# A change to a kernel

A Trainium2 kernel in Tile. Each change is traced through the code before it is run; then its result is given, and at the end why.

## The inputs

From the reference program:

~~~python
D_MODEL = 1024
BATCH = 1
SEQ = 1024
DEPTH = 1
A_HEADS = D_MODEL // 128
A_HEAD_DIM = 64
A_WIDTH = A_HEADS * A_HEAD_DIM
A_PATTERNS = ((128, 1), (512, 4), (2048, 16))
BLK = 128
NEG = -1e30
B_HEADS = D_MODEL // 256
B_EXPAND = 128
B_HEAD_V = 128
B_WIDTH_K = B_HEADS * B_EXPAND
B_WIDTH = B_HEADS * B_HEAD_V
B_CHUNK = 64
FFN_HIDDEN = ((8 * D_MODEL // 3 + 255) // 256) * 256
PLE_DIM = 256
EPS = 1e-6
IN_SIZES = (A_WIDTH, A_WIDTH, A_WIDTH,
            B_WIDTH_K, B_WIDTH_K, B_WIDTH, B_WIDTH,
            D_MODEL, D_MODEL)
IN_TOTAL = sum(IN_SIZES)
IN_SPLITS = [int(s) for s in np.cumsum(IN_SIZES)[:-1]]
kernel_name = "hybrid_dilated_attn_hgrn2_gated_merge"
_first_inputs = setup_inputs
_narrow_inputs = setup_inputs
_drawn_inputs = setup_inputs
def setup_inputs(seed: int = 0) -> dict:
    key = jax.random.key(seed)
    ks = jax.random.split(key, 20)
    nrm = lambda k, shape, fan_in: jax.random.normal(k, shape, jnp.float32) * (fan_in ** -0.5)
    gain = lambda k, shape: 1.0 + 0.01 * jax.random.normal(k, shape, jnp.float32)
    return {
        "x": jax.random.normal(ks[0], (BATCH, SEQ, D_MODEL), jnp.float32),
        "p": jax.random.normal(ks[1], (DEPTH, BATCH, SEQ, PLE_DIM), jnp.float32),
        "norm_mix": gain(ks[2], (DEPTH, D_MODEL)),
        "w_in": nrm(ks[3], (DEPTH, D_MODEL, IN_TOTAL), D_MODEL),
        "hg_lb": 0.1 * jax.random.normal(ks[4], (DEPTH + 1, B_WIDTH_K), jnp.float32),
        "hg_norm": gain(ks[5], (DEPTH, B_HEAD_V)),
        "w_a_up": nrm(ks[6], (DEPTH, A_WIDTH, D_MODEL), A_WIDTH),
        "w_b_up": nrm(ks[7], (DEPTH, B_WIDTH, D_MODEL), B_WIDTH),
        "w_out": nrm(ks[8], (DEPTH, D_MODEL, D_MODEL), D_MODEL),
        "norm_ffn": gain(ks[9], (DEPTH, D_MODEL)),
        "w_gu": nrm(ks[10], (DEPTH, D_MODEL, 2 * FFN_HIDDEN), D_MODEL),
        "w_down": nrm(ks[11], (DEPTH, FFN_HIDDEN, D_MODEL), FFN_HIDDEN),
        "norm_ple": gain(ks[12], (DEPTH, D_MODEL)),
        "w_pe": nrm(ks[13], (DEPTH, PLE_DIM, D_MODEL), PLE_DIM),
        "w_pg": nrm(ks[14], (DEPTH, D_MODEL, D_MODEL), D_MODEL),
        "norm_final": gain(ks[15], (D_MODEL,)),
    }
def setup_inputs(seed=0):
    import zlib
    import numpy as np
    out = dict(_first_inputs(seed))
    spreads = {}
    factors = {}
    for name, (base, spread) in spreads.items():
        noise = np.random.default_rng([zlib.crc32(name.encode()), seed]).standard_normal(out[name].shape)
        drawn = base * np.exp(spread * noise) if base else spread * noise
        out[name] = __import__('jax').numpy.asarray(drawn.astype(out[name].dtype))
    for name, factor in factors.items():
        out[name] = (out[name] * factor).astype(out[name].dtype)
    return out
def setup_inputs(seed=0):
    out = dict(_narrow_inputs(seed))
    wider = {'norm_mix': 8.82, 'hg_norm': 12.0, 'norm_ffn': 9.75, 'norm_ple': 12.0, 'norm_final': 6.44}
    for name, times in wider.items():
        mean = out[name].mean()
        out[name] = (mean + times * (out[name] - mean)).astype(out[name].dtype)
    return out
def setup_inputs(seed=0):
    import zlib
    import numpy as np
    out = dict(_drawn_inputs(seed))
    spreads = {}
    factors = {'norm_ple': 3.035}
    for name, (base, spread) in spreads.items():
        noise = np.random.default_rng([zlib.crc32(name.encode()), seed]).standard_normal(out[name].shape)
        drawn = base * np.exp(spread * noise) if base else spread * noise
        out[name] = __import__('jax').numpy.asarray(drawn.astype(out[name].dtype))
    for name, factor in factors.items():
        out[name] = (out[name] * factor).astype(out[name].dtype)
    return out
~~~

## The kernel

This version passes the check below.

~~~python
import math
from collections import deque
from contextlib import ExitStack
from itertools import islice
import numpy as np
import concourse.bass as bass
import concourse.tile as tile
from concourse import mybir
from concourse._compat import with_exitstack
F32 = mybir.dt.float32
F32R = mybir.dt.float32r
U8 = mybir.dt.uint8
AF = mybir.ActivationFunctionType
ALU = mybir.AluOpType
PSUM = bass.MemoryType.PSUM
DRAM = bass.MemoryType.DRAM
P = 128
S = 1024
D = 1024
KD = D // P
NTOK = S // P
AW = 512
NPAIR = 4
HB = 4
FH = 2816
NF = FH // P
LEFT_AHEAD = 5
GROUPS = (4, 6, 6, 6)
KORDER = (0, 4, 1, 5, 2, 6, 3, 7)
WARM = 12
FILL_A, SCALE_A = (2, 2, 2, 0), (1.2, 1.2, 1.2, 1.2)
FILL_B, SCALE_B = (2, 0, 2, 8), (2.5, 2.5, 2.5, 2.5)
EPS = 1e-6
LEVELS = (64, 32, 16, 8, 4, 2, 1)
V_MIX, V_FFN, V_PLE, V_FIN, V_LB0, V_LB1, V_HGN = 0, 8, 16, 24, 32, 36, 40
NVEC = 41
class Ring:
    count = 0
    def __init__(self, pool, tags):
        self.pool, self.tags, self.n = pool, list(tags), 0
    def next(self, shape, dtype, name):
        tag = self.tags[self.n % len(self.tags)]
        self.n += 1
        Ring.count += 1
        return self.pool.tile(list(shape), dtype, tag=tag, name=f"{name}_{Ring.count}")
class Filler:
    def __init__(self):
        self.queue, self.credit = deque(), 0.0
    def add(self, gen):
        self.queue.append(gen)
        return gen
    def step(self):
        gen = self.queue[0]
        try:
            return next(gen)
        except StopIteration:
            self.queue.popleft()
            return 0.0
    def run(self, us):
        self.credit += us
        while self.queue and self.credit > 0:
            self.credit -= self.step()
        if not self.queue:
            self.credit = 0.0
    def finish(self, gen=None):
        while self.queue if gen is None else gen in self.queue:
            self.step()
    def along(self, chain, scale):
        for us in chain:
            self.run(us * scale)
def drain(gen):
    for _ in gen:
        pass
@with_exitstack
def block_kernel(ctx: ExitStack, tc: tile.TileContext, a: dict, out: bass.AP):
    nc = tc.nc
    pe, dve, act, pool = nc.tensor, nc.vector, nc.scalar, nc.gpsimd
    cp = ctx.enter_context(tc.tile_pool(name="cp", bufs=1))
    sm = ctx.enter_context(tc.tile_pool(name="sm", bufs=8))
    sb = ctx.enter_context(tc.tile_pool(name="sb", bufs=1))
    ps = ctx.enter_context(tc.tile_pool(name="ps", bufs=1, space=PSUM))
    dr = ctx.enter_context(tc.tile_pool(name="dr", bufs=1, space=DRAM))
    def ring(ids):
        return Ring(sb, [f"s{i}" for i in ids])
    def half_ring(ids):
        return Ring(sb, [f"h{i}" for i in ids])
    def pring(*tags):
        return Ring(ps, tags)
    ident = cp.tile([P, P], F32, name="ident")
    ones = cp.tile([P, P], F32, name="ones")
    lmask = cp.tile([P, len(LEVELS), P // 2], U8, name="lmask")
    vec = cp.tile([P, NVEC], F32, name="vec")
    eps = cp.tile([P, 1], F32, name="eps")
    dve.memset(ones, 1.0)
    dve.memset(eps, EPS)
    def f32(t):
        return t.bitcast(F32)
    RAW, HI, LO = ring(range(0, 3)), ring(range(3, 6)), ring(range(6, 9))
    def weight(src, shape, hi_ring=None, lo_ring=None):
        raw = RAW.next(shape, F32, "wr")
        nc.sync.dma_start(raw, src)
        hi = (hi_ring or HI).next(shape, F32R, "wh")
        lo = (lo_ring or LO).next(shape, F32R, "wl")
        pool.tensor_scalar(hi, raw, 1.0, 0.0, ALU.mult, ALU.add)
        dve.tensor_sub(lo, raw, f32(hi))
        return hi, lo
    def weight_parts(src, shape):
        raw, hi, lo = RAW.next(shape, F32, "wr"), HI.next(shape, F32R, "wh"), LO.next(shape, F32R, "wl")
        def part(j):
            ks = slice(4 * j, 4 * j + 4)
            nc.sync.dma_start(raw[:, ks], src[:, ks])
            pool.tensor_scalar(hi[:, ks], raw[:, ks], 1.0, 0.0, ALU.mult, ALU.add)
            dve.tensor_sub(lo[:, ks], raw[:, ks], f32(hi)[:, ks])
        return (hi, lo), part
    def gemm_steps(dst, w, x, c0, n, ks):
        hi, lo = w
        for k in ks:
            xh, xl = x[k]
            pe.matmul(dst, hi[:, k, :], xh[:, c0 : c0 + n], start=(k == ks[0]), stop=False)
            pe.matmul(dst, hi[:, k, :], xl[:, c0 : c0 + n], start=False, stop=False)
            pe.matmul(dst, lo[:, k, :], xh[:, c0 : c0 + n], start=False, stop=(k == ks[-1]))
            yield 3 * 0.214 * n / 512
    def gemm(*args):
        drain(gemm_steps(*args))
    def newton(y, acc, tmp):
        dve.tensor_mul(tmp, y, y)
        dve.scalar_tensor_tensor(tmp, tmp, -0.5, acc, op0=ALU.mult, op1=ALU.mult)
        dve.scalar_tensor_tensor(y, tmp, 1.5, y, op0=ALU.add, op1=ALU.mult)
    def rstd_rep(dst, sq, bank, inv, t1, t2, first=True):
        pe.matmul(bank, ones, sq, start=first, stop=True)
        act.activation(dst, bank, AF.Abs_reciprocal_sqrt, bias=eps, scale=inv)
        act.activation(t1, bank, AF.Identity, bias=eps, scale=inv)
        newton(dst, t1, t2)
    def split_gain(src, gcol, hi, lo):
        act.activation(hi, src, AF.Identity, scale=vec[:, gcol : gcol + 1])
        dve.scalar_tensor_tensor(lo, src, vec[:, gcol : gcol + 1], f32(hi), op0=ALU.mult, op1=ALU.subtract)
    H = ring(range(9, 25))
    SQ = ring([48])
    MS = pring("pt0", "pt1")
    TMP = ring([37, 38])
    w_q0, part_q = weight_parts(a["w_in"][0], [P, KD, P])
    w_k0, part_k = weight_parts(a["w_in"][1], [P, KD, P])
    XR, SQT = ring(range(25, 33)), ring(range(33, 37))
    halves = [slice(0, 512), slice(512, 1024)]
    xg = []
    sqs = SQ.next([P, S], F32, "sqs")
    nc.scalar.dma_start(vec, a["vec"])
    scratch = cp.tile([P, 1], F32, name="scratch")
    act.activation(scratch, eps, AF.Square)
    warm = MS.next([P, 512], F32, "warm")
    for _ in range(WARM):
        pe.matmul(warm[:, :P], ones, ones, start=True, stop=True)
    for k in range(KD):
        xr = XR.next([P, S], F32, "xr")
        h, l = H.next([P, S], F32R, "xh"), H.next([P, S], F32R, "xl")
        for c, cs in enumerate(halves if k == 0 else [slice(0, S)]):
            nc.sync.dma_start(xr[:, cs], a["xT"][k][:, cs])
            if k == 0 and c == 0:
                part_q(0)
            split_gain(xr[:, cs], V_MIX + k, h[:, cs], l[:, cs])
        xg.append((h, l))
        if k in (0, 1, 2):
            (lambda: part_k(0), lambda: part_q(1), lambda: part_k(1))[k]()
        if k == 0:
            act.activation(sqs, xr, AF.Square)
        else:
            sq = SQT.next([P, S], F32, "sq")
            act.activation(sq, xr, AF.Square)
            (pool if k % 2 else dve).tensor_add(sqs, sqs, sq)
    nc.sync.dma_start(ident, a["ident"])
    lm = ring([45]).next([P, len(LEVELS), P // 2], F32, "lm")
    nc.sync.dma_start(lm, a["lmask"])
    dve.tensor_copy(lmask, lm)
    NB = ring([47]).next([P, S], F32, "nb")
    nc.sync.dma_start(NB, a["nb"])
    RS = ring([46])
    rs = RS.next([P, S], F32, "rs")
    t1, t2 = TMP.next([P, S], F32, "t"), TMP.next([P, S], F32, "t")
    for c in range(2):
        cs = slice(c * 512, c * 512 + 512)
        rstd_rep(rs[:, cs], sqs[:, cs], MS.next([P, 512], F32, "ms"), 1.0 / D, t1[:, cs], t2[:, cs])
    bank = MS.next([P, 512], F32, "ms")
    for t in range(NTOK):
        pe.matmul(bank[:, t : t + 1], sqs[:, t * P : (t + 1) * P], ones[:, 0:1], start=True, stop=True)
    rn = cp.tile([P, NTOK], F32, name="rn")
    rna = cp.tile([P, NTOK], F32, name="rna")
    rnb = cp.tile([P, NTOK], F32, name="rnb")
    act.activation(rn, bank[:, :NTOK], AF.Abs_reciprocal_sqrt, bias=eps, scale=1.0 / D)
    act.activation(rna, bank[:, :NTOK], AF.Identity, bias=eps, scale=1.0 / D)
    newton(rn, rna, rnb)
    MM = pring("b0", "b1", "b2", "sp", "ov")
    QK, VR, PR, PT = ring(range(25, 37)), ring(range(37, 41)), ring(range(41, 45)), ring([45, 48])
    EV, OT = half_ring([0, 1, 2]), half_ring([3])
    ya_dram = dr.tile([NPAIR, P, S], F32, name="ya_dram")
    yb_dram = dr.tile([HB, P, S], F32, name="yb_dram")
    sg_dram = dr.tile([16, P, S], F32, name="sg_dram")
    def proj_chunk(dst, w, c, scale=None):
        cs = slice(c * 512, c * 512 + 512)
        b = MM.next([P, 512], F32, "mm")
        yield from gemm_steps(b, w, xg, c * 512, 512, range(KD))
        if scale is None:
            dve.tensor_mul(dst, b, rs[:, cs])
        else:
            dve.scalar_tensor_tensor(dst, b, scale, rs[:, cs], op0=ALU.mult, op1=ALU.mult)
    def qk_gemm(p, res, wq=None, wk=None):
        halves = [(slice(64 * h, 64 * h + 64), slice(64 - 64 * h, 128 - 64 * h)) for h in range(2)]
        wq = wq or weight(a["w_in"][2 * p], [P, KD, P])
        wk = wk or weight(a["w_in"][2 * p + 1], [P, KD, P])
        qs = [QK.next([P, S], F32R, "q") for _ in halves]
        ks = [(QK.next([P, S], F32R, "kh"), QK.next([P, S], F32R, "kl")) for _ in halves]
        for c in range(2):
            cs = slice(c * 512, c * 512 + 512)
            ev = EV.next([P, 512], F32, "ev")
            yield from proj_chunk(ev, wq, c, -0.125)
            for q, (s_, o_) in zip(qs, halves):
                act.copy(q[s_, cs], ev[s_])
                pool.tensor_sub(q[o_, cs], ev[s_], f32(q)[s_, cs])
        for c in range(2):
            cs = slice(c * 512, c * 512 + 512)
            ev = EV.next([P, 512], F32, "ev")
            yield from proj_chunk(ev, wk, c)
            for (kh, kl), (s_, o_) in zip(ks, halves):
                act.copy(kh[s_, cs], ev[s_])
                act.copy(kh[o_, cs], ev[s_])
                pool.tensor_sub(kl[s_, cs], ev[s_], f32(kh)[s_, cs])
                pool.tensor_scalar(kl[o_, cs], f32(kl)[s_, cs], 1.0, 0.0, ALU.mult, ALU.add)
        res += [[q, kh, kl] for q, (kh, kl) in zip(qs, ks)]
    def nat_gemm(b, wts, t):
        ts_ = slice(t * P, (t + 1) * P)
        for k in range(KD):
            hi, lo = wts[k // 4]
            xh, xl = xg[k]
            pe.matmul(b, xh[:, ts_], hi[:, k % 4, :], start=(k == 0), stop=False)
            pe.matmul(b, xh[:, ts_], lo[:, k % 4, :], start=False, stop=False)
            pe.matmul(b, xl[:, ts_], hi[:, k % 4, :], start=False, stop=(k == KD - 1))
            yield 3 * 0.107
    def v_gemm(half, vs):
        wts = [weight(a["w_v"][half, j], [P, 4, 256]) for j in range(2)]
        for t in range(NTOK):
            if t % 2 == 0:
                vs.append(VR.next([P, 2, 4, 2, 64], F32R, "v"))
            v = vs[-1]
            b = MM.next([P, 512], F32, "mm")[:, :256]
            yield from nat_gemm(b, wts, t)
            bv = b.rearrange("p (h d) -> p h d", h=4)
            r = rn[:, t : t + 1]
            act.activation(v[:, t % 2, :, 0, :], bv, AF.Identity, scale=r)
            dve.scalar_tensor_tensor(
                v[:, t % 2, :, 1, :], bv, r, f32(v)[:, t % 2, :, 0, :], op0=ALU.mult, op1=ALU.subtract
            )
    def gate_gemm(j):
        w = weight(a["w_in"][20 + j], [P, KD, P])
        for c in range(2):
            ev = EV.next([P, 512], F32, "gt")
            yield from proj_chunk(ev, w, c)
            nc.sync.dma_start(sg_dram[(j % 2) * 8 + j // 2][:, c * 512 : c * 512 + 512], ev)
    SEG = {1: (256,), 2: (256,), 3: (384,), 4: (512,), 5: (512, 256), 6: (512, 256), 7: (512, 384), 8: (512, 512)}
    def attend(p, h, qk, vs):
        q, kh, kl = qk
        hh = (2 * p + h) % 4
        s_, o_ = slice(64 * h, 64 * h + 64), slice(64 - 64 * h, 128 - 64 * h)
        for g in range(2):
            rows = []
            for i in range(4 * g, 4 * g + 4):
                n = (i + 1) * P
                sp = ps.tile([P, S], F32, tag="sp", name=f"sp{p}{h}{i}")
                k0 = 0
                for w in SEG[i + 1]:
                    ks = slice(k0, k0 + w)
                    pe.matmul(sp[:, ks], q[:, i * P : i * P + P], kh[:, ks], start=True, stop=False)
                    pe.matmul(sp[:, ks], q[:, i * P : i * P + P], kl[:, ks], start=False, stop=True)
                    k0 += w
                pr = PR.next([P, S], F32, "p")
                m = sm.tile([P, 1], F32, tag="m", name="m")
                den = sm.tile([P, 1], F32, tag="den", name="den")
                rd = sm.tile([P, 1], F32, tag="rd", name="rd")
                dve.tensor_tensor_reduce(
                    out=pr[:, :n], in0=sp[:, :n], in1=NB[:, S - n :], op0=ALU.add, op1=ALU.min,
                    scale=1.0, scalar=3e38, accum_out=m,
                )
                act.activation(pr[:, :n], pr[:, :n], AF.Exp, bias=m, scale=-1.0, accum_out=den)
                dve.reciprocal(rd, den)
                pool.tensor_scalar(pr[:, :n], pr[:, :n], rd, 0.0, ALU.mult, ALU.add)
                rows.append(pr)
                yield 0.4 + 0.9 * (i + 1) / 8
            yield 2.0
            ov = ps.tile([P, 512], F32, tag="ov", name=f"ov{p}{h}{g}")
            nj = 4 * g + 4
            def pv(j, c0, pth):
                lv = vs[j // 2][:, j % 2, hh].rearrange("p a d -> p (a d)")
                pe.matmul(ov[:, c0:], lv, pth[:, 0, c0:], start=(j == 0), stop=False)
                pe.matmul(ov[:, c0:], lv, pth[:, 1, c0:], start=False, stop=(j == nj - 1))
            behind = None
            for j in range(nj):
                i0 = max(0, j - 4 * g)
                pt = ps.tile([P, 512], F32, tag=f"pt{j % 2}", name=f"pt{p}{h}{g}{j}")
                for i in range(i0, 4):
                    pe.transpose(pt[:, i * P : (i + 1) * P], rows[i][:, j * P : (j + 1) * P], ident)
                c0 = i0 * P
                pth = PT.next([P, 2, 512], F32R, "pt")
                act.copy(pth[:, 0, c0:], pt[:, c0:])
                dve.tensor_sub(pth[:, 1, c0:], pt[:, c0:], f32(pth)[:, 0, c0:])
                yield 0.6
                if behind:
                    pv(*behind)
                behind = (j, c0, pth)
            yield 0.8
            pv(*behind)
            ot = OT.next([P, 512], F32, "ot")
            act.copy(ot[s_], ov[o_])
            dve.tensor_add(ot[s_], ov[s_], ot[s_])
            nc.sync.dma_start(ya_dram[p][s_, g * 512 : g * 512 + 512], ot[s_])
    HP = pring("sp", "pt0", "pt1", "ov")
    VN = ring(range(25, 29))
    FR, QR, GR, KR = ring([29, 30]), ring([31, 32]), ring([33, 34]), ring([35, 47])
    ER, AR = ring([38, 39, 40]), ring([41])
    QE, KE, KN, ST = ring([42]), ring([43]), ring([44]), ring([45])
    N1, N2, N3 = ring([48]), ring([36]), ring([37])
    lb, oml = cp.tile([P, HB], F32, name="lb"), cp.tile([P, HB], F32, name="oml")
    e0, e1 = cp.tile([P, HB], F32, name="e0"), cp.tile([P, HB], F32, name="e1")
    l0, l1 = vec[:, V_LB0 : V_LB0 + HB], vec[:, V_LB1 : V_LB1 + HB]
    dve.tensor_max(lb, l0, l1)
    dve.tensor_sub(e0, l0, lb)
    dve.tensor_sub(e1, l1, lb)
    act.activation(e0, e0, AF.Exp)
    act.activation(e1, e1, AF.Exp)
    dve.tensor_add(e1, e0, e1)
    dve.reciprocal(e1, e1)
    dve.tensor_mul(lb, e0, e1)
    dve.tensor_scalar(oml, lb, -1.0, 1.0, ALU.mult, ALU.add)
    def ib_gemm(half, vn):
        wts = [weight(a["w_ib"][half, j], [P, 4, 256]) for j in range(2)]
        vn += [VN.next([P, 4, 256], F32, "vn") for _ in range(2)]
        for t in range(NTOK):
            b = MM.next([P, 512], F32, "mm")[:, :256]
            yield from nat_gemm(b, wts, t)
            act.activation(vn[t // 4][:, t % 4, :], b, AF.Identity, scale=rn[:, t : t + 1])
    def hg_proj(hd, res):
        f, q, g = FR.next([P, S], F32, "f"), QR.next([P, S], F32, "qb"), GR.next([P, S], F32, "gb")
        for j, t in enumerate((f, g, q)):
            w = weight(a["w_in"][8 + 3 * hd + j], [P, KD, P])
            for c in range(2):
                yield from proj_chunk(t[:, c * 512 : c * 512 + 512], w, c)
            if j == 0:
                act.activation(f, f, AF.Sigmoid)
                pool.tensor_scalar(f, f, oml[:, hd : hd + 1], lb[:, hd : hd + 1], ALU.mult, ALU.add)
                k = KR.next([P, S], F32, "kb")
                pool.tensor_scalar(k, f, -1.0, 1.0, ALU.mult, ALU.add)
            if j == 1:
                sg = N3.next([P, S], F32, "sg")
                act.activation(sg, g, AF.Sigmoid)
                pool.tensor_mul(g, g, sg)
                act.activation(f, f, AF.Ln)
                for c in range(NTOK):
                    cs = slice(c * P, (c + 1) * P)
                    dve.tensor_tensor_scan(f[:, cs], ones, f[:, cs], 0.0, op0=ALU.mult, op1=ALU.add)
        res.update(b=f, k=k, q=q, g=g)
        if hd % 2 == 0:
            res["vn"] = []
            yield from ib_gemm(hd // 2, res["vn"])
    def hg_head(hd, b, k, q, g, vn):
        v0 = (hd % 2) * P
        vch = lambda c: vn[c // 4][:, c % 4, v0 : v0 + P]
        b3 = b.rearrange("p (n t) -> p n t", n=NTOK)
        A = AR.next([P, NTOK, P], F32, "A")
        for c in range(2):
            gp = HP.next([P, 512], F32, "g")
            for j in range(4):
                cs = slice((4 * c + j) * P, (4 * c + j + 1) * P)
                pe.matmul(gp[:, j * P : (j + 1) * P], k[:, cs], q[:, cs], start=True, stop=True)
            dve.tensor_mul(
                A[:, 4 * c : 4 * c + 4, :], gp.rearrange("p (n t) -> p n t", n=4),
                ident.unsqueeze(1).to_broadcast([P, 4, P]),
            )
        yield 1.5
        def halves_of_blocks(hl):
            view = lambda t: t.rearrange("p (n two h) -> p n two h", two=2, h=hl)
            e = ER.next([P, S], F32, "e")
            ev, bv, kv, qv = view(e), view(b), view(k), view(q)
            ref = bv[:, :, 0, hl - 1 : hl].to_broadcast([P, S // (2 * hl), hl])
            dve.tensor_sub(ev[:, :, 0, :], ref, bv[:, :, 0, :])
            pool.tensor_sub(ev[:, :, 1, :], bv[:, :, 1, :], ref)
            act.activation(e, e, AF.Exp)
            dve.tensor_mul(ev[:, :, 0, :], ev[:, :, 0, :], kv[:, :, 0, :])
            pool.tensor_mul(ev[:, :, 1, :], ev[:, :, 1, :], qv[:, :, 1, :])
            return e
        ahead = [halves_of_blocks(hl) for hl in LEVELS[:2]]
        for l, hl in enumerate(LEVELS):
            e = ahead.pop(0)
            if l + 2 < len(LEVELS):
                ahead.append(halves_of_blocks(LEVELS[l + 2]))
            gp = HP.next([P, 512], F32, "g")
            right = e.rearrange("p (c n two h) -> p c n two h", c=NTOK, two=2, h=hl)[:, :, :, 1, :]
            for c in range(NTOK):
                pe.matmul(gp[:, c * 64 : c * 64 + 64], e[:, c * P : (c + 1) * P], right[:, c], start=True, stop=True)
            dve.copy_predicated(
                A.rearrange("p c (n two h) -> p c n two h", two=2, h=hl)[:, :, :, 1, :],
                lmask[:, l : l + 1, :].rearrange("p c (n h) -> p c n h", h=hl).to_broadcast([P, NTOK, 64 // hl, hl]),
                gp.rearrange("p (c n h) -> p c n h", c=NTOK, h=hl),
            )
            yield 1.0
        eb = sm.tile([P, NTOK], F32, tag="eb", name="eb")
        act.activation(eb, b3[:, :, P - 1], AF.Exp)
        ke = KE.next([P, S], F32, "ke")
        ke3 = ke.rearrange("p (n t) -> p n t", n=NTOK)
        pool.tensor_sub(ke3, b3[:, :, P - 1 : P].to_broadcast([P, NTOK, P]), b3)
        act.activation(ke, ke, AF.Exp)
        pool.tensor_mul(ke, ke, k)
        qe = QE.next([P, S], F32, "qe")
        act.activation(qe, b, AF.Exp)
        pool.tensor_mul(qe, qe, q)
        kn = KN.next([P, S], F32, "kn")
        st = ST.next([P, NTOK, P], F32, "st")
        yield 1.5
        for c in range(2):
            n = 4 if c == 0 else 3
            tp = HP.next([P, 512], F32, "g")
            for j in range(n):
                cs = slice((4 * c + j) * P, (4 * c + j + 1) * P)
                pe.transpose(tp[:, j * P : (j + 1) * P], ke[:, cs], ident)
            act.copy(kn[:, c * 512 : c * 512 + n * P], tp[:, : n * P])
            yield 1.0
        for c in range(2):
            n = 4 if c == 0 else 3
            dp = HP.next([P, 512], F32, "g")
            for j in range(n):
                ch = 4 * c + j
                cs = slice(ch * P, (ch + 1) * P)
                pe.matmul(dp[:, j * P : (j + 1) * P], kn[:, cs], vch(ch), start=True, stop=True)
                if ch == 0:
                    dve.tensor_copy(st[:, 1, :], dp[:, :P])
                else:
                    dve.scalar_tensor_tensor(
                        st[:, ch + 1, :], st[:, ch, :], eb[:, ch : ch + 1], dp[:, j * P : (j + 1) * P],
                        op0=ALU.mult, op1=ALU.add,
                    )
            yield 1.5
        t1, t2 = N1.next([P, S], F32, "t1"), N2.next([P, S], F32, "t2")
        rsb = N3.next([P, S], F32, "rsb")
        for c in range(2):
            op = HP.next([P, 512], F32, "g")
            for j in range(4):
                ch = 4 * c + j
                cs = slice(ch * P, (ch + 1) * P)
                pe.matmul(op[:, j * P : (j + 1) * P], vch(ch), A[:, ch, :], start=True, stop=(ch == 0))
                if ch:
                    pe.matmul(op[:, j * P : (j + 1) * P], st[:, ch, :], qe[:, cs], start=False, stop=True)
            cs = slice(c * 512, c * 512 + 512)
            act.activation(t1[:, cs], op, AF.Square)
            dve.tensor_mul(g[:, cs], op, g[:, cs])
            yield 1.2
            rstd_rep(rsb[:, cs], t1[:, cs], HP.next([P, 512], F32, "ms"), 1.0 / P, t1[:, cs], t2[:, cs])
            dve.scalar_tensor_tensor(
                g[:, cs], g[:, cs], vec[:, V_HGN : V_HGN + 1], rsb[:, cs], op0=ALU.mult, op1=ALU.mult
            )
        nc.sync.dma_start(yb_dram[hd], g)
    fill = Filler()
    gates = iter(range(16))
    def add_gates(n):
        for _, j in zip(range(n), gates):
            fill.add(gate_gemm(j))
    qk, vs = [], []
    drain(qk_gemm(0, qk, w_q0, w_k0))
    MM = pring("b0", "b1", "b2")
    drain(v_gemm(0, vs))
    for p in range(NPAIR):
        qk_next, vs_next, need = [], vs, None
        if p + 1 < NPAIR:
            need = fill.add(qk_gemm(p + 1, qk_next))
        else:
            hg0 = {}
            need = fill.add(hg_proj(0, hg0))
        add_gates(FILL_A[p])
        for h in range(2):
            fill.along(attend(p, h, qk[h], vs), SCALE_A[p])
        if p == 1:
            vs_next = []
            need = fill.add(v_gemm(1, vs_next))
        fill.finish(need)
        qk, vs = qk_next, vs_next
    hg = hg0
    for hd in range(HB):
        hg_next, need = {}, None
        if hd + 1 < HB:
            need = fill.add(hg_proj(hd + 1, hg_next))
        add_gates(FILL_B[hd])
        fill.along(hg_head(hd, **hg), SCALE_B[hd])
        fill.finish(need)
        hg_next.setdefault("vn", hg["vn"])
        hg = hg_next
    fill.finish()
    MM = pring("b0", "b1", "b2", "sp", "pt0", "pt1", "ov")
    def mm():
        return MM.next([P, 512], F32, "mm")
    def split(src, hr, lr):
        h, l = hr.next([P, S], F32R, "h"), lr.next([P, S], F32R, "l")
        act.copy(h, src)
        dve.tensor_sub(l, src, f32(h))
        return h, l
    YH, YW, SG = ring(range(25, 41)), ring([41, 42, 43, 44]), ring([45, 46, 47, 48])
    yx = []
    for j in range(8):
        yr = YW.next([P, S], F32, "yr")
        nc.sync.dma_start(yr, ya_dram[j] if j < 4 else yb_dram[j - 4])
        yx.append(split(yr, YH, YH))
    MH = ring(range(9, 25))
    mx = []
    for d in range(KD):
        w = weight(a["w_up"][d], [P, KD, P])
        sa, sb_ = SG.next([P, S], F32, "sa"), SG.next([P, S], F32, "sb")
        nc.sync.dma_start(sa, sg_dram[d])
        nc.sync.dma_start(sb_, sg_dram[8 + d])
        act.activation(sa, sa, AF.Sigmoid)
        act.activation(sb_, sb_, AF.Sigmoid)
        for c in range(2):
            cs = slice(c * 512, c * 512 + 512)
            for sg, k0 in ((sa, 0), (sb_, 4)):
                b = mm()
                gemm(b, w, yx, c * 512, 512, range(k0, k0 + 4))
                dve.tensor_mul(sg[:, cs], b, sg[:, cs])
        pool.tensor_add(sa, sa, sb_)
        mx.append(split(sa, MH, MH))
    x1_dram = dr.tile([KD, P, S], F32, name="x1_dram")
    act_dram = dr.tile([NF, P, S], F32, name="act_dram")
    def pair(r, name):
        return [r.next([P, 512], F32, name) for _ in range(2)]
    def square(d, c, x, sums, sq_ring, eng):
        if d == 0:
            act.activation(sums[c], x, AF.Square)
        else:
            sq = sq_ring.next([P, 512], F32, "sq")
            act.activation(sq, x, AF.Square)
            eng.tensor_add(sums[c], sums[c], sq)
    def token_scale(rs, sums, tmps):
        for c in range(2):
            rstd_rep(rs[c], sums[c], mm(), 1.0 / D, tmps[0], tmps[1])
    c0, c1 = halves
    def block(slots, src):
        t = slots.next([P, 2, 512], F32R, "B")
        act.copy(t[:, 0], src)
        dve.tensor_sub(t[:, 1], src, f32(t)[:, 0])
        return t
    def right_b11(f, i, n, slots):
        return block(slots, f[i][:, c0])
    def right_t1(f, i, n, slots):
        dve.tensor_sub(f[i][:, c0], f[i][:, c1], f[i][:, c0])
        return block(slots, f[i][:, c0])
    def right_t3(f, i, n, slots):
        pool.tensor_sub(f[i][:, c1], f[i + n][:, c1], f[i][:, c1])
        return block(slots, f[i][:, c1])
    def right_b21(f, i, n, slots):
        return block(slots, f[i + n][:, c0])
    def right_b22(f, i, n, slots):
        return block(slots, f[i + n][:, c1])
    def right_t4(f, i, n, slots):
        pool.tensor_sub(f[i + n][:, c1], f[i + n][:, c1], f[i][:, c0])
        dve.tensor_sub(f[i + n][:, c0], f[i + n][:, c0], f[i + n][:, c1])
        return block(slots, f[i + n][:, c0])
    def right_t2(f, i, n, slots):
        return block(slots, f[i + n][:, c1])
    RIGHT = (right_b11, right_t1, right_t3, right_b21, right_b22, right_t4, right_t2)
    RS = [list(range(35 + 4 * j, 39 + 4 * j)) for j in range(3)] + [list(range(9 + 4 * j, 13 + 4 * j)) for j in range(4)]
    SUMS, RS2 = half_ring([0, 1]), half_ring([2, 3])
    XS, XG = ring([25, 26]), ring(range(27, 35))
    SLOTS = [ring(r) for r in RS]
    sums = pair(SUMS, "sums")
    xs, right = [], [[] for _ in RIGHT]
    for d in range(KD):
        x = XS.next([P, S], F32, "x1")
        nc.sync.dma_start(x, a["xT"][d])
        w = weight(a["w_out"][d], [P, KD, P])
        for cs in halves:
            b = mm()
            gemm(b, w, mx, cs.start, 512, range(KD))
            dve.tensor_add(x[:, cs], b, x[:, cs])
        nc.sync.dma_start(x1_dram[d], x)
        g = XG.next([P, S], F32, "xg")
        xs.append(g)
        for c, cs in enumerate(halves):
            act.activation(g[:, cs], x[:, cs], AF.Identity, scale=vec[:, V_FFN + d : V_FFN + d + 1])
        for j in (0, 1) if d < 4 else (2,):
            right[j].append(RIGHT[j](xs, d % 4, 4, SLOTS[j]))
        for c, cs in enumerate(halves):
            square(d, c, x[:, cs], sums, RS2, pool)
    for j in range(3, 7):
        right[j] = [RIGHT[j](xs, i, 4, SLOTS[j]) for i in range(4)]
    QU, SF, T = ring(range(3, 8)), ring([47, 48]), ring(range(29, 35))
    UB = (pring("b0", "b1", "b2", "ov"), pring("pt0", "pt1", "sp"))
    units = 0
    def lefts():
        gu = [(a["w_gu"][2 * ft], a["w_gu"][2 * ft + 1], 4) for ft in range(NF)]
        dn = [(a[f"w_dn{gi}"][d], a[f"w_dn{gi}"][d + 4], G // 2) for gi, G in enumerate(GROUPS) for d in range(4)]
        for src0, src1, n in gu + dn:
            w0, w1 = RAW.next([P, 2 * n, P], F32, "w0"), RAW.next([P, 2 * n, P], F32, "w1")
            nc.sync.dma_start(w0, src0)
            nc.sync.dma_start(w1, src1)
            a11, a12, a21, a22 = w0[:, :n], w0[:, n:], w1[:, :n], w1[:, n:]
            s12, s34 = SF.next([P, 2, n, P], F32, "s12"), SF.next([P, 2, n, P], F32, "s34")
            s1, s2, s3, s4 = s12[:, 0], s12[:, 1], s34[:, 0], s34[:, 1]
            pool.tensor_add(s1, a21, a22)
            pool.tensor_sub(s3, a11, a21)
            pool.tensor_sub(s2, s1, a11)
            pool.tensor_sub(s4, a12, s2)
            for src in (a11, s1, s3, a12, s4, a22, s2):
                q = QU.next([P, 2, n, P], F32R, "q")
                act.copy(q[:, 0], src)
                dve.tensor_sub(q[:, 1], src, f32(q)[:, 0])
                yield q
    left_gen, left_ahead = lefts(), []
    def product(dst, n, right, more=False):
        left_ahead.extend(islice(left_gen, LEFT_AHEAD - len(left_ahead)))
        q = left_ahead.pop(0)
        for k in range(n):
            bh, bl = right[k][:, 0], right[k][:, 1]
            pe.matmul(dst, q[:, 0, k], bh, start=not more and k == 0, stop=False, skip_group_check=more)
            pe.matmul(dst, q[:, 0, k], bl, start=False, stop=False, skip_group_check=more)
            pe.matmul(dst, q[:, 1, k], bh, start=False, stop=k == n - 1, skip_group_check=more)
    def unit(n, right, after=lambda j: None):
        nonlocal units
        if units % 2 == 0:
            b1, b2, b3, b4 = (UB[0].next([P, 512], F32, "u") for _ in range(4))
        else:
            b1, b2 = (UB[1].next([P, 512], F32, "u") for _ in range(2))
            b34 = UB[1].next([P, 2, 512], F32, "u")
            b3, b4 = b34[:, 0], b34[:, 1]
        units += 1
        m, v = T.next([P, 2, 512], F32, "m"), T.next([P, 2, 512], F32, "v")
        m1, m5, m7, u = m[:, 0], m[:, 1], v[:, 0], v[:, 1]
        product(b1, n, right[0])
        act.copy(m1, b1)
        after(0)
        product(b4, n, right[1])
        act.copy(m5, b4)
        after(1)
        product(b3, n, right[2])
        act.copy(m7, b3)
        pool.tensor_add(m5, m5, m7)
        after(2)
        product(b1, n, right[3], True)
        after(3)
        product(b4, n, right[4], True)
        after(4)
        product(b3, n, right[5], True)
        after(5)
        product(b2, n, right[6])
        dve.tensor_add(u, b2, m1)
        after(6)
        return b1, b4, b3, m5, u
    AS = ring([25, 26, 27, 28])
    staged, f_next = [], 0
    def stage(G):
        nonlocal staged, f_next
        staged = []
        for ft in range(f_next, f_next + G):
            t = AS.next([P, S], F32, "as")
            nc.sync.dma_start(t, act_dram[ft])
            staged.append(t)
        f_next += G
    SLOTS = [ring(r[:3]) for r in RS]
    right_next = [None] * 7
    def produce(j):
        n = len(staged) // 2
        right_next[j] = [RIGHT[j](staged, i, n, SLOTS[j]) for i in range(n)]
    ready, TX = {}, ring([8])
    def sums_ahead(j):
        n = len(staged) // 2
        if j >= n:
            return
        f, g = staged[j], staged[j + n]
        if j < 2:
            t2, t4 = pair(TS, "ts")
        else:
            t = TX.next([P, 2, 512], F32, "ts")
            t2, t4 = t[:, 0], t[:, 1]
        dve.tensor_sub(f[:, c1], f[:, c1], f[:, c0])
        pool.tensor_sub(t2, g[:, c1], f[:, c1])
        dve.tensor_sub(t4, g[:, c0], t2)
        ready[j] = (f[:, c0], f[:, c1], f[:, c0], g[:, c0], g[:, c1], t4, t2)
    def produce_ready(j):
        right_next[j] = []
        for i in range(len(staged) // 2):
            if j == 2:
                pool.tensor_sub(ready[i][2], ready[i][6], ready[i][2])
            right_next[j].append(block(SLOTS[j], ready[i][j]))
    rs = None
    for ft in range(NF):
        if ft == NF - 1:
            stage(GROUPS[0])
        b11, b12, b21, m57, u = unit(4, right, produce if ft == NF - 1 else lambda j: None)
        if rs is None:
            rs = pair(RS2, "rs")
            token_scale(rs, sums, [T.next([P, 512], F32, "t") for _ in range(2)])
        gs, us = T.next([P, S], F32, "gs"), T.next([P, S], F32, "us")
        dve.tensor_mul(gs[:, c0], b11, rs[0])
        act.activation(gs[:, c0], gs[:, c0], AF.Silu)
        dve.tensor_add(gs[:, c1], b12, u)
        dve.tensor_mul(gs[:, c1], gs[:, c1], rs[1])
        act.activation(gs[:, c1], gs[:, c1], AF.Silu)
        dve.tensor_add(us[:, c0], b21, u)
        pool.tensor_add(us[:, c1], m57, u)
        pool.tensor_mul(us[:, c0], us[:, c0], rs[0])
        pool.tensor_mul(us[:, c1], us[:, c1], rs[1])
        dve.tensor_mul(us[:, c0], us[:, c0], gs[:, c0])
        dve.tensor_mul(us[:, c1], us[:, c1], gs[:, c1])
        nc.sync.dma_start(act_dram[ft], us)
    T, TS = ring([29, 30, 31]), half_ring([0, 1, 2, 3])
    XA = ring([RS[0][3], RS[1][3], RS[2][3], RS[3][3], RS[4][3], RS[5][3], 34, RS[6][3]])
    X3 = ring([25, 26, 27, 28, 32, 33] + RS[0][:3] + RS[1][:3] + RS[2][:3] + RS[3][:1])
    AS = ring([25, 26, 27, 28, 32, 33])
    xa, x3 = {}, {}
    def left(i):
        h, l = X3.next([P, S], F32R, "xh"), X3.next([P, S], F32R, "xl")
        for c, cs in enumerate(halves):
            split_gain(xa[i][:, cs], V_PLE + i, h[:, cs], l[:, cs])
            square(i, c, xa[i][:, cs], sums, RS2, pool)
        x3[i] = (h, l)
    def follow(j):
        for i in ((5,), (2, 6))[j] if j < 2 else ():
            left(i)
    for gi, G in enumerate(GROUPS):
        right, right_next = right_next, [None] * 7
        last = gi == len(GROUPS) - 1
        if last:
            sums = pair(SUMS, "sums")
        else:
            stage(GROUPS[gi + 1])
        for d in range(4):
            if gi == 0:
                for i in (d, d + 4):
                    xa[i] = XA.next([P, S], F32, "xa")
                    nc.sync.dma_start(xa[i], x1_dram[i])
            x, y = xa[d], xa[d + 4]
            after = lambda j: None
            if d == 3:
                after = follow if last else produce_ready
            elif d == 2 and not last:
                after = sums_ahead
            b11, b12, b21, m57, u = unit(G // 2, right, after)
            pool.tensor_add(y[:, c1], y[:, c1], m57)
            dve.tensor_add(x[:, c0], b11, x[:, c0])
            pool.tensor_add(x[:, c1], x[:, c1], u)
            pool.tensor_add(y[:, c0], y[:, c0], u)
            dve.tensor_add(x[:, c1], b12, x[:, c1])
            dve.tensor_add(y[:, c0], b21, y[:, c0])
            dve.tensor_add(y[:, c1], y[:, c1], u)
            if last and d != 2:
                for i in ((0, 4), (1,), (), (3, 7))[d]:
                    left(i)
    PX, PW = ring([10, 11, 13, 14]), ring([15, 17, 18, 19])
    WH, WL = ring([3, 4, 5, 47]), ring([6, 7, 8, 48])
    RF, T4 = ring([21, 22]), ring([29, 30, 31, 23])
    px = []
    for k in range(2):
        pr = RAW.next([P, S], F32, "pr")
        nc.sync.dma_start(pr, a["pT"][k])
        px.append(split(pr, PX, PX))
    wpe = [weight(a["w_pe"][j], [P, 2, 512], PW, PW) for j in range(2)]
    rs = None
    sumf, rf = RF.next([P, S], F32, "sumf"), RF.next([P, S], F32, "rf")
    def ple(d, w, c0, n):
        nonlocal rs
        cs = slice(c0, c0 + n)
        b = mm()[:, :n]
        gemm(b, w, x3, c0, n, KORDER)
        if rs is None:
            rs = pair(RS2, "rs3")
            token_scale(rs, sums, [T4.next([P, 512], F32, "t") for _ in range(2)])
        hi, lo = wpe[d // 4]
        o = (d % 4) * P
        b2 = mm()[:, :n]
        gemm(b2, (hi[:, :, o : o + P], lo[:, :, o : o + P]), px, c0, n, range(2))
        t = T4.next([P, 512], F32, "t")[:, :n]
        dve.tensor_mul(t, b, rs[c0 // 512][:, c0 % 512 : c0 % 512 + n])
        act.activation(t, t, AF.Sigmoid)
        dve.tensor_mul(t, b2, t)
        x = xa[d][:, cs]
        dve.tensor_add(x, x, t)
        if d == 0:
            act.activation(sumf[:, cs], x, AF.Square)
        else:
            act.activation(t, x, AF.Square)
            if d < KD - 1:
                pool.tensor_add(sumf[:, cs], sumf[:, cs], t)
        act.activation(x, x, AF.Identity, scale=vec[:, V_FIN + d : V_FIN + d + 1])
        return t
    OS = ring([25, 26])
    later = []
    def finish(c0, n, t, last):
        cs = slice(c0, c0 + n)
        t1, t2 = (T4.next([P, 512], F32, "t")[:, :n] for _ in range(2))
        b = mm()[:, :n]
        pe.matmul(b, ones, sumf[:, cs], start=True, stop=False)
        rstd_rep(rf[:, cs], t, b, 1.0 / D, t1, t2, first=False)
        if last:
            for j in range(2):
                o = OS.next([P, 4, n], F32, "o")
                for d in range(4):
                    (pool if d == 3 else dve).tensor_mul(o[:, d, :], xa[4 * j + d][:, cs], rf[:, cs])
                nc.sync.dma_start(out[4 * j : 4 * j + 4, :, cs].rearrange("d p t -> p d t"), o)
            return
        def scaled(d):
            x = xa[d][:, cs]
            (pool if d % 2 else dve).tensor_mul(x, x, rf[:, cs])
            nc.sync.dma_start(out[d][:, cs], x)
        later.extend((scaled, d) for d in range(KD))
    for d in range(4):
        w = weight(a["w_pg"][d], [P, KD, P], WH, WL)
        for cs in halves:
            ple(d, w, cs.start, 512)
    wpg = [weight(a["w_pg"][d], [P, KD, P], WH, WL) for d in range(4, KD)]
    T4 = ring([29, 30, 31, 23, 15, 17, 0, 1, 2])
    for c0, n in ((0, 512), (512, 256), (768, 256)):
        for d in range(4, KD):
            t = ple(d, wpg[d - 4], c0, n)
            for f, j in later[:2]:
                f(j)
            del later[:2]
        finish(c0, n, t, c0 == 768)
def _consts():
    r = np.arange(P)[:, None]
    col = np.arange(S)[None, :]
    off = (NTOK - 1 - col // P) * P + r - col % P
    m = ((off >= 0) & (off <= 128)).astype(np.int64)
    m += (off >= 0) & (off <= 512) & (off % 4 == 0)
    m += (off >= 0) & (off <= 2048) & (off % 16 == 0)
    nb = np.where(m > 0, -np.log(np.maximum(m, 1)), 1e30).astype(np.float32)
    s = np.arange(P)[:, None]
    lm = []
    for h in LEVELS:
        right = np.arange(P).reshape(-1, 2, h)[:, 1].reshape(1, -1)
        lm.append((s // (2 * h) == right // (2 * h)) & (s % (2 * h) < h))
    lm = np.stack(lm, 1)
    return nb, lm.astype(np.float32), np.eye(P, dtype=np.float32)
def _tiles(w):
    k, n = w.shape
    return np.ascontiguousarray(w.reshape(k // P, P, n // P, P).transpose(2, 1, 0, 3))
def _strips(w):
    return np.ascontiguousarray(w.reshape(2, 4, P, 2, 256).transpose(3, 0, 2, 1, 4))
def _layout(i):
    i = {k: np.asarray(v) for k, v in i.items()}
    w_in = i["w_in"][0]
    t = _tiles(w_in)
    order = [j for p in range(NPAIR) for j in (p, 4 + p)]
    order += [j for h in range(HB) for j in (16 + h, 24 + h, 12 + h)]
    order += [j for d in range(KD) for j in (28 + d, 36 + d)]
    gu = _tiles(i["w_gu"][0]).reshape(2, NF, P, KD, P).transpose(1, 0, 2, 3, 4).reshape(2 * NF, P, KD, P)
    cols = lambda v: v.reshape(-1, P).T
    nb, lm, ident = _consts()
    r = {
        "xT": i["x"][0].T.reshape(KD, P, S),
        "pT": i["p"][0, 0].T.reshape(2, P, S),
        "vec": np.concatenate(
            [cols(i["norm_mix"][0]), cols(i["norm_ffn"][0]), cols(i["norm_ple"][0]), cols(i["norm_final"]),
             cols(i["hg_lb"][0]), cols(i["hg_lb"][1]), cols(i["hg_norm"][0])], 1),
        "ident": ident, "lmask": lm, "nb": nb,
        "w_in": t[order],
        "w_v": _strips(w_in[:, 1024:1536]),
        "w_ib": _strips(w_in[:, 2560:3072]),
        "w_up": np.concatenate([_tiles(i["w_a_up"][0]), _tiles(i["w_b_up"][0])], 2),
        "w_out": _tiles(i["w_out"][0]),
        "w_gu": gu,
        "w_pe": i["w_pe"][0].reshape(2, P, 2, 512).transpose(2, 1, 0, 3),
        "w_pg": _tiles(i["w_pg"][0]),
    }
    f0 = 0
    for gi, G in enumerate(GROUPS):
        r[f"w_dn{gi}"] = _tiles(i["w_down"][0][f0 * P : (f0 + G) * P])
        f0 += G
    return {k: np.ascontiguousarray(v) for k, v in r.items()}
def kernel(**inputs):
    import concourse.bacc as bacc
    from concourse.bass_utils import run_bass_kernel_spmd
    nc = bacc.Bacc("TRN2", target_bir_lowering=False, num_devices=1)
    arrays = _layout(inputs)
    args = {
        k: nc.dram_tensor(k, v.shape, mybir.dt.from_np(v.dtype), kind="ExternalInput").ap() for k, v in arrays.items()
    }
    o = nc.dram_tensor("outT", (KD, P, S), F32, kind="ExternalOutput").ap()
    with tile.TileContext(nc) as tc:
        block_kernel(tc, args, o)
    r = run_bass_kernel_spmd(nc, [arrays], core_ids=[0])
    y = np.asarray(r.results[0]["outT"]).reshape(D, S)
    return np.ascontiguousarray(y.T).reshape(1, S, D)
~~~

## The check

Each version is built for the chip and then run in the instruction-level simulator with its race detector on. The run must end, and the outputs must be finite and agree with the reference within bounds. A version can fail by a data race, a semaphore race, a deadlock, NaN or inf, wrong values, a read of memory that it has not written, or a refusal by the build. The simulator fills memory that was never written with NaN and refuses most reads of bytes that still belong to an earlier tile. Tile gives a tile its slot at its first write; tiles of one tag take their slots in the order in which the code first writes them, while other ready work may be reordered; a deadlock over slots is found when the kernel is built.

## Change 1, to the kernel above

~~~diff
--- before.py
+++ after.py
@@ -25,7 +25,7 @@
 FH = 2816
 NF = FH // P
 LEFT_AHEAD = 5
-GROUPS = (4, 6, 6, 6)
+GROUPS = (6, 6, 6, 4)
 KORDER = (0, 4, 1, 5, 2, 6, 3, 7)
 WARM = 12
 FILL_A, SCALE_A = (2, 2, 2, 0), (1.2, 1.2, 1.2, 1.2)
@@ -584,7 +584,7 @@
             square(d, c, x[:, cs], sums, RS2, pool)
     for j in range(3, 7):
         right[j] = [RIGHT[j](xs, i, 4, SLOTS[j]) for i in range(4)]
-    QU, SF, T = ring(range(3, 8)), ring([47, 48]), ring(range(29, 35))
+    QU, SF, T = ring(range(3, 8)), ring([47, 48]), ring([29, 30, 31, 34, 8])
     UB = (pring("b0", "b1", "b2", "ov"), pring("pt0", "pt1", "sp"))
     units = 0
     def lefts():
@@ -646,7 +646,7 @@
         dve.tensor_add(u, b2, m1)
         after(6)
         return b1, b4, b3, m5, u
-    AS = ring([25, 26, 27, 28])
+    AS = ring([25, 26, 27, 28, 32, 33])
     staged, f_next = [], 0
     def stage(G):
         nonlocal staged, f_next
@@ -705,8 +705,7 @@
         nc.sync.dma_start(act_dram[ft], us)
     T, TS = ring([29, 30, 31]), half_ring([0, 1, 2, 3])
     XA = ring([RS[0][3], RS[1][3], RS[2][3], RS[3][3], RS[4][3], RS[5][3], 34, RS[6][3]])
-    X3 = ring([25, 26, 27, 28, 32, 33] + RS[0][:3] + RS[1][:3] + RS[2][:3] + RS[3][:1])
-    AS = ring([25, 26, 27, 28, 32, 33])
+    X3 = ring([25, 26, 27, 28, 32, 33] + [r[2] for r in RS[:6]] + RS[0][:2] + RS[1][:2])
     xa, x3 = {}, {}
     def left(i):
         h, l = X3.next([P, S], F32R, "xh"), X3.next([P, S], F32R, "xl")
@@ -714,9 +713,6 @@
             split_gain(xa[i][:, cs], V_PLE + i, h[:, cs], l[:, cs])
             square(i, c, xa[i][:, cs], sums, RS2, pool)
         x3[i] = (h, l)
-    def follow(j):
-        for i in ((5,), (2, 6))[j] if j < 2 else ():
-            left(i)
     for gi, G in enumerate(GROUPS):
         right, right_next = right_next, [None] * 7
         last = gi == len(GROUPS) - 1
@@ -731,10 +727,8 @@
                     nc.sync.dma_start(xa[i], x1_dram[i])
             x, y = xa[d], xa[d + 4]
             after = lambda j: None
-            if d == 3:
-                after = follow if last else produce_ready
-            elif d == 2 and not last:
-                after = sums_ahead
+            if not last and d >= 2:
+                after = sums_ahead if d == 2 else produce_ready
             b11, b12, b21, m57, u = unit(G // 2, right, after)
             pool.tensor_add(y[:, c1], y[:, c1], m57)
             dve.tensor_add(x[:, c0], b11, x[:, c0])
@@ -743,12 +737,12 @@
             dve.tensor_add(x[:, c1], b12, x[:, c1])
             dve.tensor_add(y[:, c0], b21, y[:, c0])
             dve.tensor_add(y[:, c1], y[:, c1], u)
-            if last and d != 2:
-                for i in ((0, 4), (1,), (), (3, 7))[d]:
-                    left(i)
-    PX, PW = ring([10, 11, 13, 14]), ring([15, 17, 18, 19])
+            if last:
+                left(d)
+                left(d + 4)
+    PX, PW = ring([9, 10, 13, 14]), ring([17, 18, 21, 22])
     WH, WL = ring([3, 4, 5, 47]), ring([6, 7, 8, 48])
-    RF, T4 = ring([21, 22]), ring([29, 30, 31, 23])
+    RF, T4 = ring([43, 44]), ring([29, 30, 31, 23])
     px = []
     for k in range(2):
         pr = RAW.next([P, S], F32, "pr")
@@ -808,7 +802,7 @@
         for cs in halves:
             ple(d, w, cs.start, 512)
     wpg = [weight(a["w_pg"][d], [P, KD, P], WH, WL) for d in range(4, KD)]
-    T4 = ring([29, 30, 31, 23, 15, 17, 0, 1, 2])
+    T4 = ring([29, 30, 31, 23, 17, 18, 0, 1, 2])
     for c0, n in ((0, 512), (512, 256), (768, 256)):
         for d in range(4, KD):
             t = ple(d, wpg[d - 4], c0, n)
~~~

### Trace

1. The hunks, in the diff's order.
 - `GROUPS = (6, 6, 6, 4)`: sizes of the four down-projection groups, with `w_dn{gi}` built from the same constant.
 - `T` of the up phase: from `ring(range(29, 35))`, six slots, to `ring([29, 30, 31, 34, 8])`, five slots.
 - The first `AS` grows from s25..s28 to s25..s28, s32, s33.
 - `X3` is reordered, and the second `AS` definition is removed.
 - `follow` is removed, and `after` is chosen from `not last and d >= 2`.
 - `left(d)` and `left(d + 4)` now run after each `d` of the last group.
 - `PX`, `PW` and `RF` move to other slots, and the last `T4` takes 17, 18 in place of 15, 17.

2. `GROUPS`. The sum is 6+6+6+4 = 22 = NF. `_layout` and `lefts` iterate over the same tuple, so `n = G // 2` gives 3, 3, 3, 2 both in `dn` and in `unit(G // 2, ...)`. `f0` runs 0, 6, 12, 18 and ends at 22; `f_next` follows it. `stage(GROUPS[0])` at `ft == NF - 1` reads `act_dram[0..5]`, all stored by earlier trips. This closes.

3. `T` in the up phase. The tiles drawn on the first trip, ft = 0, are counted by hand. `unit` runs `m, v = T.next(...), T.next(...)`: index 0 gives s29 for `m`, index 1 gives s30 for `v`. After `unit`, `rs is None` holds, so `token_scale(rs, sums, [T.next([P, 512], F32, "t") for _ in range(2)])` draws index 2, s31, and index 3, s34. Then `gs, us = T.next(...), T.next(...)` draws index 4, s8, for `gs`, and index 5, which is 5 mod 5 = 0, s29, for `us`. The old ring had six slots, and the same draws were s29, s30, s31, s32, s33, s34, with no repeat.

4. Question: is `m` finished with s29 before `us` must take it? `m` holds `m1 = m[:, 0]` and `m5 = m[:, 1]`. `unit` returns `b1, b4, b3, m5, u`, unpacked as `b11, b12, b21, m57, u`, so `m57` is a view of `m`. The code order after `gs` is:
 - `dve.tensor_add(us[:, c0], b21, u)`, the first write of `us`;
 - `pool.tensor_add(us[:, c1], m57, u)`, which reads `m` and writes `us`.

 The pool `sb` has `bufs=1`, so tag s29 has one slot. The first write of `us` needs that slot, which is freed only when every access of `m` is done. The last access of `m` is the `pool.tensor_add`, and its destination is `us`, which has no slot until `m` is released.

5. Can reordering escape it? If the GpSimd add were taken before the DVE add, it would itself be the first write of `us`. It would then need the slot of a tile that it reads. In either order, the slot waits on an instruction that waits on the slot. Releases follow tiles, not halves, so the fact that `m1` is finished does not help: both halves belong to one `m` tile. The cycle does not depend on timing.

6. Could the two `t` tiles be skipped, or drawn from another ring? `rs = None` stands just before `for ft in range(NF)`, so the branch is taken at ft = 0. `T` is rebound only after the loop, by `T, TS = ring([29, 30, 31]), ...`. The draws are therefore six from this ring. `pair(RS2, "rs")` draws from half slots h2 and h3 and does not change the count.

7. The later trips, for comparison. Each draws four tiles: ft = 1 starts at index 6: `m` s30, `v` s31, `gs` s34, `us` s8. These are four different slots. A middle trip, ft = 10, starts at index 6 + 9*4 = 42: s31, s34, s8, s29, again distinct. The last, ft = 21, starts at 86: s30, s31, s34, s8. Only ft = 0 wraps onto its own live tile.

8. The new slot s8 in `T`. Before it, s8 is in the `LO` ring, whose last tiles belong to the `w_out` weights; those are released after their matmuls. `QU` covers s3..s7, so s8 is not shared with it. `TX = ring([8])` is first used in `sums_ahead`, in the down phase, after the `T` tiles on s8 have been consumed. This place closes by itself.

9. `AS` on s32 and s33. Those slots held `XG` tiles, read by the `RIGHT` producers before the up phase, and `T` no longer names them. Six staged tiles fit six slots, with `SLOTS` of three per factor for n = 3. The ring index continues at 6, 12 and 18, each a multiple of six, so the last group of four sits on s25..s28. This closes.

10. `X3`. The list has 6 + 6 + 2 + 2 = 16 slots: s25, s26, s27, s28, s32, s33, s37, s41, s45, s11, s15, s19, s35, s36, s39, s40. Eight calls of `left` draw two each, 16 in all. The `SLOTS` rings have made 9 draws by the last group, so its two tiles use the first two slots of each `RS` list, and the third is free once group 2 is done. The last four slots are drawn in `left(3)` and `left(7)`, written after the final `unit`, whose products are the last readers of `right[0]` and `right[1]`. Every index 0..7 of `x3` is written before `gemm(b, w, x3, ...)`. This closes.

11. `after`. For groups 0 to 2, `d == 2` gives `sums_ahead`, `d == 3` gives `produce_ready`, as before. The last group gets the empty lambda. No remaining line names `follow`. `sums_ahead` for j >= n returns early; n = 3 uses `TX` for j = 2, and n = 2 does not.

12. `PX` (s9, s10, s13, s14), `PW` (s17, s18, s21, s22) and `RF` (s43, s44) name the first two slots of `RS[3]` to `RS[6]` and `RS[2]`, all released after the last products. None is in `X3` or `XA` (s38, s42, s46, s12, s16, s20, s34, s24). The last `T4` takes s17 and s18, which hold `wpe[0]`, read only for d < 4; `wpe[1]` is on s21 and s22. This closes.

13. Weighing. Slots, shapes and operands elsewhere hold up. The one fault is the ring of five against six draws at ft = 0: `us` falls on the slot of `m`, whose second half is an input of the instruction that writes `us`. It is certain on every schedule and is a cycle over slots, so the build should report a deadlock before any value is computed.

Verdict before the run: it deadlocks (chance of passing: 2 in 100).

### Result

The version deadlocked.

~~~text
DeadlockException: Deadlock detected!
Tile xa_1352_10528 (needed by I-10529, InstDMACopy from kernel.py::727) is waiting for a slot of tag 's38' of pool 'sb' (bufs=1); all of that tag's slots are held by B_838_6955.
Tile xa_1353_10530 (needed by I-10531, InstDMACopy from kernel.py::727) is waiting for a slot of tag 's42' of pool 'sb' (bufs=1); all of that tag's slots are held by B_839_6959.
Tile xa_1372_10646 (needed by I-10647, InstDMACopy from kernel.py::727) is waiting for a slot of tag 's12' of pool 'sb' (bufs=1); all of that tag's slots are held by B_885_7273.
Tile xa_1389_10759 (needed by I-10760, InstDMACopy from kernel.py::727) is waiting for a slot of tag 's16' of pool 'sb' (bufs=1); all of that tag's slots are held by B_889_7285.
Tile xa_1371_10644 (needed by I-10645, InstDMACopy from kernel.py::727) is waiting for a slot of tag 's46' of pool 'sb' (bufs=1); all of that tag's slots are held by B_879_7255.
Tile xa_1414_10891 (needed by I-10892, InstDMACopy from kernel.py::727) is waiting for a slot of tag 's24' of pool 'sb' (bufs=1); all of that tag's slots are held by B_897_7317.
Tile xa_1390_10761 (needed by I-10762, InstDMACopy from kernel.py::727) is waiting for a slot of tag 's20' of pool 'sb' (bufs=1); all of that tag's slots are held by B_893_7305.
Tile w1_959_7695 (needed by I-7697, InstDMACopy from kernel.py::596) is waiting for a slot of tag 's1' of pool 'sb' (bufs=1); all of that tag's slots are held by w0_939_7554.
Tile q_943_7564 (needed by I-7565, InstTensorCopy from kernel.py::606) is waiting for a slot of tag 's7' of pool 'sb' (bufs=1); all of that tag's slots are held by q_921_7437.
Tile w0_976_7833 (needed by I-7835, InstDMACopy from kernel.py::595) is waiting for a slot of tag 's2' of pool 'sb' (bufs=1); all of that tag's slots are held by w1_940_7555.
Tile us_930_7487 (needed by I-7494, InstTensorTensor from kernel.py::700) is waiting for a slot of tag 's29' of pool 'sb' (bufs=1); all of that tag's slots are held by m_902_7324.
[cut]
~~~

## Trying a fix

Steps 3 to 5 found it: us_930 waits for s29, held by m_902, the sixth draw on five slots; the xa, w0, w1 and q lines are waits downstream. The cure draws the two one-time temporaries from s32 and s33, idle until the first stage call.

~~~diff
--- before.py
+++ after.py
@@ -690,5 +690,5 @@
         if rs is None:
             rs = pair(RS2, "rs")
-            token_scale(rs, sums, [T.next([P, 512], F32, "t") for _ in range(2)])
+            token_scale(rs, sums, pair(ring([32, 33]), "t"))
         gs, us = T.next([P, S], F32, "gs"), T.next([P, S], F32, "us")
         dve.tensor_mul(gs[:, c0], b11, rs[0])
~~~

Every up trip now draws four tiles from five slots; at ft = 0 they are s29, s30, s31 and s34. The temporaries follow the finished XG tiles and precede the staged AS tiles. The main risk is the PSUM draws in token_scale: they fall on ov and b0, held by live unit banks, and still need the b12 addition into gs to run early, as in the passing kernel. That gs has its own tag, so it can. No second fault shows. Chance of passing: 90 in 100.

The patched version passed the check.

The run confirms that the slot cycle is gone and that no second fault follows in the check; the patched version was not run on a chip. The patch cures the fault: it adds no ordering beyond what the slots need and keeps all of the change's hunks. It only moves two one-time temporaries. By the same reading s27 and s28, also idle until the first `stage` call, could have held them; that was not tried.

## Why change 1 failed

The rule is that a tile takes its slot at its first write, so with `bufs=1` no remaining access of the tile that still holds the slot may itself be, or have to wait for, a write of the new tile. It comes from the check's statement on slots, and the build's message bears it out. Before the change, `range(29, 35)` gave the first trip's six draws six different slots.

On a chip. The build stops while the instructions are being ordered, so no program exists and nothing reaches a chip.

The trace in hindsight. The forecast of a deadlock was right, and by the true cause. Steps 3 to 5 decided it, and they hold.

Step 1 has a false phrase: "`X3` is reordered". Its membership changes too: s43, s44 and s9 leave, and s11, s15 and s19 enter. Step 10 lists the new slots correctly, so nothing followed from it.

The places weighed in steps 8 to 12 stand in the patched version, which passed with all of those hunks together; no run tested one of them alone.

To carry over. When a ring of single-buffered tags is shortened, count every draw of the first trip, one-time draws included, and check that no tile lands on the slot of an earlier tile whose remaining accesses write the new tile or must wait for it.
